# A change to a kernel

A Trainium2 kernel in Tile. Each change is traced through the code before it is run; then its result is given, and at the end why.

## The inputs

From the reference program:

~~~python
D_MODEL = 1024
BATCH = 1
SEQ = 512
DEPTH = 2
GRID_W = 64
CHUNK = 128
Q_BLOCK = 128
N_HEADS = 8
N_KV_HEADS = 2
HEAD_DIM = 64
GQA_GROUP = N_HEADS // N_KV_HEADS
ATTN_WIDTH = N_HEADS * HEAD_DIM
KV_WIDTH = N_KV_HEADS * HEAD_DIM
SG_HEADS = 8
SG_HEAD_DIM = 64
SG_WIDTH = SG_HEADS * SG_HEAD_DIM
MIX_WIDTH = ATTN_WIDTH + SG_WIDTH
IN_WIDTH = ATTN_WIDTH + 2 * KV_WIDTH + 2 * SG_WIDTH
D_FF = 2816
CONV_W = 3
ROPE_THETA = 10000.0
EPS = 1e-6
MIX_WIDTH_2 = D_MODEL
ATTN_HEAD_DIM = 64
ATTN_WIDTH_2 = MIX_WIDTH_2 // 4
ATTN_HEADS = ATTN_WIDTH_2 // ATTN_HEAD_DIM
DILATED_PATTERNS = ((128, 1), (512, 4), (2048, 16))
CONV_CH = MIX_WIDTH_2 // 4
CONV_WIDTH = 31
GDN_HEAD_DIM = 128
GDN_WIDTH = MIX_WIDTH_2 - ATTN_WIDTH_2 - CONV_CH
GDN_HEADS = GDN_WIDTH // GDN_HEAD_DIM
GDN_CONV_WIDTH = 4
GDN_CHUNK = 64
FFN_HIDDEN = ((8 * D_MODEL + 3 * 256 - 1) // (3 * 256)) * 256
IN_WIDTH_2 = sum(IN_SPLIT_SIZES)
RMS_EPS = 1e-6
LN_EPS = 1e-5
L2_EPS = 1e-6
def setup_inputs(seed=0):
    out = dict(first_inputs(seed))
    for name, value in second_inputs(seed + 1).items():
        if name != "x":
            out[name + "_2"] = value
    return out
def setup_inputs(seed=0):
    import zlib
    import numpy as np
    out = dict(_drawn_inputs(seed))
    spreads = {}
    factors = {}
    for name, (base, spread) in spreads.items():
        noise = np.random.default_rng([zlib.crc32(name.encode()), seed]).standard_normal(out[name].shape)
        drawn = base * np.exp(spread * noise) if base else spread * noise
        out[name] = jnp.asarray(drawn.astype(out[name].dtype))
    for name, factor in factors.items():
        out[name] = (out[name] * factor).astype(out[name].dtype)
    return out
~~~

## The kernel

This version passes the check below. Parts that the changes do not touch are left out, as marked.

~~~python
from contextlib import ExitStack
import numpy as np
import concourse.bass as bass
import concourse.tile as tile
from concourse import mybir
from concourse._compat import with_exitstack
F32 = mybir.dt.float32
F32R = mybir.dt.float32r
U8 = mybir.dt.uint8
AF = mybir.ActivationFunctionType
ALU = mybir.AluOpType
AX = mybir.AxisListType
# ... lines 13 to 18 left out
KF = 22
# ... lines 20 to 43 left out
class Driver:
# ... lines 45 to 53 left out
    def job(self, gen):
        self.jobs.append(gen)
    def _step_fg(self):
# ... lines 57 to 65 left out
        try:
            r = next(best[4])
        except StopIteration:
# ... lines 69 to 76 left out
    def _step_dense(self):
        n = 0
        while True:
# ... lines 80 to 88 left out
            try:
                r = next(j[1])
            except StopIteration:
# ... lines 92 to 110 left out
    K = Ctx()
    K.tc, K.nc, K.A, K.out = tc, tc.nc, A, out
    ep = lambda **kw: ctx.enter_context(tc.tile_pool(**kw))
    K.const = ep(name="const", bufs=1)
    K.xp = ep(name="xp", bufs=1)
    K.hp = ep(name="hp", bufs=16)
    K.wp = ep(name="wp", bufs=3)
    K.tp = ep(name="tp", bufs=2)
    K.np = ep(name="np", bufs=2)
    K.psd = ep(name="psd", bufs=3, space=PSUM)
    K.psm = ep(name="psm", bufs=5, space=PSUM)
    K.uid = 0
    K.drv = Driver()
    K.wlist, K.wraw, K.wsplit, K.wpos, K.wfree = [], [], [], 0, 0
    K.wkept, K.keep = set(), None
    K.pool = None
    return K
def tl(K, tag, bufs, dt=F32, n=512, pool=None):
    return (pool or K.pool).tile([128, n], dt, tag=tag, bufs=bufs, name=_nm(K, tag))
def x_slot(K, k, nm="x"):
    return K.xp.tile([128, 512], F32, tag=f"x{k}", name=_nm(K, nm))
def x_spill(K):
    for k in range(KD):
        K.nc.sync.dma_start(out=K.xd[k], in_=K.x[k])
def x_fill(K):
    K.x = [x_slot(K, k) for k in range(KD)]
    for k in range(KD):
        K.nc.sync.dma_start(out=K.x[k], in_=K.xd[k])
def h_tile(K, nm="h", dt=F32R):
    return K.hp.tile([128, 512], dt, tag="h", name=_nm(K, nm))
def tiny(K, n, tag="t", bufs=3):
    w = (n + 7) // 8 * 8
    return K.tp.tile([128, w], F32, tag=f"{tag}_{w}", bufs=bufs, name=_nm(K, tag))[:, :n]
# ... lines 144 to 146 left out
    return K.psd.tile([128, 512], F32, tag="d", name=_nm(K, "pd"))
def ps_m(K):
    return K.psm.tile([128, 512], F32, tag="m", name=_nm(K, "pm"))
# ... lines 150 to 162 left out
def plan_w(K, layers):
    A, W = K.A, K.wlist
    def add(src, n=1024):
# ... lines 166 to 168 left out
    for blk, i in layers:
        if blk == "1":
# ... lines 171 to 175 left out
            for t in range(KF):
                add(A["w_up"][i, t])
                add(A["w_up"][i, KF + t])
            for m in range(8):
                add(A["w_down"][i, m], KF * 128)
        else:
# ... lines 182 to 186 left out
            for t in range(KF):
                add(A["w_gate_2"][i, t])
                add(A["w_up_2"][i, t])
            for m in range(6):
                add(A["w_down_2"][i, m], KF * 128)
            for k0 in range(0, KF, 8):
                for m in (6, 7):
                    n = min(1024, KF * 128 - k0 * 128)
# ... lines 195 to 197 left out
def load_w(K):
    _, src, n = K.wlist[len(K.wraw)]
    raw = K.wp.tile([128, 1024], F32, tag="wr", bufs=2, name=_nm(K, "wr"))
    K.nc.sync.dma_start(out=raw[:, :n], in_=src)
    K.wraw.append(raw)
def w_ahead(K, upto, fine=False):
# ... lines 204 to 206 left out
    while len(K.wsplit) < min(upto, len(K.wlist)) and len(K.wsplit) < K.wfree + 3:
        j = len(K.wsplit)
        raw, n = K.wraw[j], K.wlist[j][2]
        if j in K.wkept:
            if K.keep is None:
                break
# ... lines 213 to 221 left out
        hi = K.wp.tile([128, 1024], F32R, tag="wh", name=_nm(K, "wh"))
        lo = K.wp.tile([128, 1024], F32R, tag="wl", name=_nm(K, "wl"))
        with K.tc.high_priority(offset=0 if fine else 300):
            if n == THIN:
                nc.gpsimd.memset(hi[:, 2 * n:2 * n + 64].bitcast(F32), 0.0)
                parts = hi[:, :2 * n].rearrange("p (k s m) -> p k s m", s=2, m=32)
                src = raw[:, :n].rearrange("p (k m) -> p k m", m=32)
                nc.scalar.copy(out=parts[:, :, 0, :], in_=src)
                nc.vector.tensor_tensor(parts[:, :, 1, :], src, parts[:, :, 0, :].bitcast(F32), ALU.subtract)
                lo = hi
            else:
                step = 512 if fine else n
                for c in range(0, n, step):
                    cs = slice(c, min(c + step, n))
                    nc.scalar.copy(out=hi[:, cs], in_=raw[:, cs])
                    nc.vector.tensor_tensor(lo[:, cs], raw[:, cs], hi[:, cs].bitcast(F32), ALU.subtract)
        K.wsplit.append((hi, lo))
def next_w(K, want):
    pos = K.wpos
    assert str(K.wlist[pos][0]) == str(want), (pos, K.wlist[pos][0], want)
    K.wpos += 1
    w_ahead(K, pos + 1)
    assert len(K.wsplit) > pos, "no room for weights"
    return K.wsplit[pos]
def done_w(K, n=1, fine=False):
    K.wfree += n
    w_ahead(K, K.wpos + n, fine)
def mm3(K, ps, hi, lo, k, xhi, xlo, start, stop):
    nc = K.nc
    if isinstance(hi, list):
        hi, lo, k = hi[k // 4], lo[k // 4], k % 4
    wh, wl = hi[:, k * 128:(k + 1) * 128], lo[:, k * 128:(k + 1) * 128]
    nc.tensor.matmul(ps, wh, xhi, start=start, stop=False)
    nc.tensor.matmul(ps, wh, xlo, start=False, stop=False)
    nc.tensor.matmul(ps, wl, xhi, start=False, stop=stop)
def job_parts(H):
    if not H.split_jobs:
        return [slice(0, 512)]
    H.split_jobs -= 1
    return HALF
def deliver(K, H, post, ps, opened):
    ok = lambda: H.rB is not None and (opened is None or opened())
    if ok():
        post(ps)
        return
    def g():
        yield ok
        post(ps)
        yield 0, 0
    K.drv.spawn(g(), -2)
def fed(H, p, k):
    return lambda: H.fed[p.stop > 256] > k
def thin_job(K, src, H, post, opened=None):
    def g():
        yield lambda: K.wpos - K.wfree <= 2
        ps = ps_d(K)
        w, _ = next_w(K, src)
        parts = job_parts(H)
        for p in parts:
            for k in range(KD):
                yield fed(H, p, k)
                wk = w[:, k * 64:k * 64 + 128]
                K.nc.tensor.matmul(ps[:, p], wk, H.hi[k][:, p], start=(k == 0), stop=False)
                K.nc.tensor.matmul(ps[:, p], wk, H.lo[k][:, p], start=False, stop=(k == KD - 1))
                if k == 1:
                    w_ahead(K, K.wpos + 1)
                yield 2 * MM / len(parts)
# ... lines 289 to 295 stand in the diff
        H.spare -= spare
        ps = ps_m(K) if spare else ps_d(K)
        hi, lo = next_w(K, src)
        parts = job_parts(H)
        for p in parts:
            for k in range(KD):
                yield fed(H, p, k)
                mm3(K, ps[:, p], hi, lo, k, H.hi[k][:, p], H.lo[k][:, p], k == 0, k == KD - 1)
                if k == 1:
                    w_ahead(K, K.wpos + 1)
                if k < KD - 1 or p is not parts[-1]:
                    yield 3 * MM / len(parts)
# ... lines 308 to 313 stand in the diff
        ps = ps_d(K)
        for k0 in range(0, KF, 8):
            hi, lo = next_w(K, src)
            for k in range(min(8, KF - k0)):
                mm3(K, ps, hi, lo, k, gh[k0 + k], gl[k0 + k], k0 + k == 0, k0 + k == KF - 1)
                if k == 1:
                    w_ahead(K, K.wpos + 1)
                yield 3 * MM
            done_w(K)
        post(ps)
    K.drv.job(g())
def last_pair(K, src, xh, xl, order, post, keep=None):
    n = len(order)
    def g():
        yield lambda: K.wpos - K.wfree <= 1
        ps = [[ps_m(K), ps_m(K)], [ps_d(K), ps_d(K)]]
        def mm(p, hv, j, w):
            hs, k = HALF[hv], order[p]
            mm3(K, ps[hv][j][:, :256], *w[j], p % 8 if n > 8 else k, xh[k][:, hs], xl[k][:, hs], p == 0, p == n - 1)
        ws = []
        if n > 8:
            w = [next_w(K, src(6)), next_w(K, src(7))]
            for p in range(8):
                for c in range(4):
                    mm(p, c // 2, c % 2, w)
                if p in (1, 3):
                    K.keep = keep
                    w_ahead(K, K.wpos + p // 2 + 1)
                    K.keep = None
                yield 6 * MM
            done_w(K, 2, True)
            ws.append([next_w(K, src(6)), next_w(K, src(7))])
        ws.append([next_w(K, src(6)), next_w(K, src(7))])
        p0 = 8 if n > 8 else 0
        for hv in range(2):
            for j in range(2):
                for p in range(p0, n):
                    yield lambda: xh[order[p]] is not None
                    mm(p, hv, j, ws[(p - p0) // 8])
                    yield 1.5 * MM
                yield lambda: post() is not None
                post().add_half(6 + j, ps[hv][j][:, :256], hv)
                if hv:
                    done_w(K, 1, True)
            post().stats(hv)
    K.drv.job(g())
def split_into(K, hi, lo, src, act=True):
    nc = K.nc
    if act:
        nc.scalar.copy(out=hi, in_=src)
    else:
        nc.gpsimd.tensor_scalar(hi, src, 1.0, 0.0, ALU.mult, ALU.add)
    nc.vector.tensor_tensor(lo, src, hi.bitcast(F32), ALU.subtract)
UP, DN = slice(0, 64), slice(64, 128)
def stack_q(K, sa, sb, src):
    nc = K.nc
    for s, own, other in ((sa, UP, DN), (sb, DN, UP)):
        nc.scalar.copy(out=s[own, :], in_=src[own, :])
        nc.vector.tensor_tensor(s[other, :], src[own, :], s[own, :].bitcast(F32), ALU.subtract)
def low_keys(K):
    lo = tl(K, "nsq", 2, F32R, pool=K.np), tl(K, "nsq", 2, F32R, pool=K.np)
    for t, other in zip(lo, (DN, UP)):
        K.nc.gpsimd.memset(t[other, :].bitcast(F32), 0.0)
    return lo
def stack_k(K, ka, kb, lo, src):
    nc = K.nc
    for s, l, own, other in ((ka, lo[0], UP, DN), (kb, lo[1], DN, UP)):
        nc.scalar.copy(out=s[own, :], in_=src[own, :])
        nc.scalar.copy(out=s[other, :], in_=src[own, :])
        nc.vector.tensor_tensor(l[own, :], src[own, :], s[own, :].bitcast(F32), ALU.subtract)
def tok_sums(K, acc, n=4, tag="ts"):
    v = tiny(K, n, tag)
    K.nc.vector.tensor_reduce(v, tok_transpose(K, acc).rearrange("p (a d) -> p a d", a=n), AX.X, ALU.add)
    return v
def soon(K):
    return K.tc.high_priority(offset=150)
def rsqrt_of(K, src, n, scale, eps, tag):
    nc = K.nc
    v = tiny(K, n, tag + "v")
    r = tiny(K, n, tag + "r")
    with soon(K):
        nc.vector.tensor_scalar(v, src, scale, eps, ALU.mult, ALU.add)
        nc.gpsimd.tensor_tensor(r, v, K.mhalf.to_broadcast([128, n]), ALU.pow)
    return r
def bcast_cols(K, r, sb=None):
    nc = K.nc
    ps = ps_m(K)
    for b in range(NB):
        nc.tensor.transpose(ps[:, b * 128:(b + 1) * 128], r[:, b:b + 1].to_broadcast([128, 128]), K.ident)
    if sb is not None:
        nc.scalar.copy(out=sb, in_=ps)
        return sb
    return ps
class Norm:
    def __init__(self, K, gcol):
        self.K, self.gcol = K, gcol
        self.hi, self.lo = [None] * KD, [None] * KD
        self.acc = None
        self.split_jobs = self.spare = 0
        self.rB = None
        self.fed = [0, 0]
    def feed_half(self, k, x, hv):
        K, nc = self.K, self.K.nc
        g = self.gcol[:, k:k + 1]
        hs = HALF[hv]
        if hv == 0:
            self.hi[k], self.lo[k] = h_tile(K, "hh"), h_tile(K, "hl")
        hi, lo = self.hi[k][:, hs], self.lo[k][:, hs]
        nc.scalar.activation(out=hi, in_=x[:, hs], func=AF.Identity, scale=g)
        nc.vector.scalar_tensor_tensor(lo, x[:, hs], g, hi.bitcast(F32), ALU.mult, ALU.subtract)
        self.fed[hv] = k + 1
    def square(self, k, x, sq):
        K, nc = self.K, self.K.nc
        if k == 0:
            self.acc = tl(K, "nacc", 1, pool=K.np)
            nc.scalar.activation(out=self.acc, in_=x, func=AF.Square)
            return
        nc.scalar.activation(out=sq, in_=x, func=AF.Square)
        (nc.vector if k == KD - 1 else nc.gpsimd).tensor_tensor(self.acc, self.acc, sq, ALU.add)
    def feed(self, k, x, last, squares=True):
        K, nc = self.K, self.K.nc
        g = self.gcol[:, k:k + 1]
        hi, lo = h_tile(K, "hh"), h_tile(K, "hl")
        nc.scalar.activation(out=hi, in_=x, func=AF.Identity, scale=g)
        nc.vector.scalar_tensor_tensor(lo, x, g, hi.bitcast(F32), ALU.mult, ALU.subtract)
        self.hi[k], self.lo[k] = hi, lo
        self.fed = [k + 1, k + 1]
        if not squares:
            return
        if self.acc is None:
            self.acc = tl(K, "nacc", 1, pool=K.np)
            nc.scalar.activation(out=self.acc, in_=x, func=AF.Square)
        else:
            sq = tl(K, "nsq", 2, pool=K.np)
            nc.scalar.activation(out=sq, in_=x, func=AF.Square)
            (nc.vector if last else nc.gpsimd).tensor_tensor(self.acc, self.acc, sq, ALU.add)
    def finish(self, then=None):
        K = self.K
        def g():
# ... lines 453 to 459 stand in the diff
                    yield 0, 800
            yield 0, 1500
            ps = tok_sums(K, self.acc)
            self.r = rsqrt_of(K, ps, NB, 1.0 / 1024, EPS, "norm")
            if then is not None:
                then()
            yield 436, 2400
            self.rB = bcast_cols(K, self.r, tl(K, "nrB", 1, pool=K.np))
            yield 436, 0
        K.drv.spawn(g(), -1)
def tok_transpose(K, src):
    ps = ps_m(K)
    for b in range(NB):
        K.nc.tensor.transpose(ps[:, b * 128:(b + 1) * 128], src[:, b * 128:(b + 1) * 128], K.ident)
    return ps
def rope(K, q, cos, sin, sh, a):
    nc = K.nc
    nc.vector.stream_shuffle(sh, q, SWAP16)
    nc.gpsimd.tensor_tensor(a, q, cos, ALU.mult)
    nc.vector.tensor_tensor(sh, sh, sin, ALU.mult)
    nc.vector.tensor_tensor(a, a, sh, ALU.add)
def block1_mix(K, i, H, F):
    nc, A, drv = K.nc, K.A, K.drv
    cols = K.cols1[i]
    col = lambda name, j=0, n=1: cols[:, C1[name] + j:C1[name] + j + n]
    w_in = A["w_in"][i]
    sgT = [tl(K, "sgT", 2), tl(K, "sgT", 2)]
    for j in range(2):
        K.side.dma_start(out=sgT[j], in_=A["sg_w"][i][:, j * 512:(j + 1) * 512])
    sgb = tl(K, "sgb", 1)
    for h in range(8):
        K.side.dma_start(out=sgb[(h % 2) * 64:(h % 2) * 64 + 64, (h // 2) * 128:(h // 2) * 128 + 128],
                            in_=A["sg_b"][i, h:h + 1, :].to_broadcast([64, 128]))
    rr2 = tiny(K, NB, "r2")
    H.finish(lambda: nc.vector.tensor_tensor(rr2, H.r, H.r, ALU.mult))
    b2 = lambda t: t.rearrange("p (b o) -> p b o", o=1).to_broadcast([128, NB, 2])
    h2 = lambda t: t.rearrange("p (b h) -> p b h", h=2)
    mh, ml = [None] * 8, [None] * 8
    st = Ctx()
    st.k = st.v = None
    st.acc_a = st.acc_s = None
    st.attn_done = 0
    st.flight = 0
    klo = low_keys(K)
    def qk_post(gcol, extra, then):
        def post(ps):
            sq = tl(K, "tmp", 5)
            nc.scalar.activation(out=sq, in_=ps, func=AF.Square)
            qg = tl(K, "qg", 1)
            nc.scalar.activation(out=qg, in_=ps, func=AF.Identity, scale=gcol)
            sh, rot = tl(K, "tmp", 5), tl(K, "ra", 1)
            def g():
                yield 0, 780
                pc = tok_sums(K, sq, 8)
                v = tiny(K, 8, "qv")
                nc.vector.tensor_tensor(h2(v), h2(pc), b2(rr2), ALU.mult)
                s = rsqrt_of(K, v, 8, extra / 64, extra * EPS, "q")
                s2 = tiny(K, 8, "qs")
                nc.gpsimd.tensor_tensor(h2(s2), h2(s), b2(H.r), ALU.mult)
                sx = tl(K, "tmp", 5)
                nc.scalar.copy(out=sx.rearrange("p (a d) -> p a d", d=64),
                               in_=s2.rearrange("p (a o) -> p a o", o=1).to_broadcast([128, 8, 64]))
                rope(K, qg, K.cos, K.sin, sh, rot)
                yield 436, 5200
                psb = tok_transpose(K, sx)
                nc.vector.tensor_tensor(rot, rot, psb, ALU.mult)
                start = then(rot)
                yield 436, 2600
                start()
# ... lines 529 to 536 left out
    def v_post(ps):
        vf = tl(K, "tmp", 5)
        nc.vector.tensor_tensor(vf, ps, H.rB, ALU.mult)
        def g():
            yield 0, 900
            pv = tok_transpose(K, vf)
            vt = tl(K, "vt", 1)
            nc.scalar.copy(out=vt, in_=pv)
            st.v = vt
        drv.spawn(g(), 1)
    def attn_chunk(c):
        def then(rot):
# ... lines 549 to 594 left out
            def normalize():
                rl = tiny(K, 8, "rl")
                nc.vector.reciprocal(rl, stc.l)
                sx = tl(K, "tmp", 5)
# ... lines 599 to 612 left out
        return then
    st.rB = {}
    def stats(which):
        acc = st.acc_a if which == "a" else st.acc_s
        def g():
            yield 0, 6000
            pc = tok_sums(K, acc)
            r = rsqrt_of(K, pc, NB, 1.0 / 512, EPS, "st" + which)
            yield 436, 3120
            st.rB[which] = bcast_cols(K, r, tl(K, "rB" + which, 1))
            yield 436, 0
        drv.spawn(g(), 0)
    def merged_split(idx, src, gcol):
# ... lines 626 to 633 left out
        else:
            sq = tl(K, "tmp", 5)
            nc.scalar.activation(out=sq, in_=src, func=AF.Square)
            nc.gpsimd.tensor_tensor(getattr(st, name), getattr(st, name), sq, ALU.add)
    vvb = [None] * 4
    st.vv = [False] * 4
    def vv_post(c):
        def post(ps):
            vv = tl(K, "pT", 5)
            nc.vector.tensor_tensor(vv, ps, H.rB, ALU.mult)
            nc.scalar.activation(out=vv, in_=vv, func=AF.Gelu_apprx_tanh)
            def g():
                yield 0, 7699
                pt = tok_transpose(K, vv)
                sq = tl(K, "tmp", 5)
                nc.scalar.activation(out=sq, in_=pt, func=AF.Square)
                ss = tiny(K, 8, "vss")
                d64 = lambda t: t.rearrange("p (a d) -> p a d", d=64)
                nc.vector.tensor_reduce(ss, d64(sq), AX.X, ALU.add)
                r = rsqrt_of(K, ss, 8, 1.0 / 64, EPS, "vv")
                vvb[c] = tl(K, "p", 6)
                nc.vector.tensor_tensor(d64(vvb[c]), d64(pt),
                                        r.rearrange("p (a o) -> p a o", o=1).to_broadcast([128, 8, 64]), ALU.mult)
                st.vv[c] = True
                yield 436, 0
            drv.spawn(g(), 1)
        return post
    st.sg_done = 0
    def u_post(c):
        def post(ps):
            u = tl(K, "pT", 5)
            nc.vector.tensor_tensor(u, ps, H.rB, ALU.mult)
            nc.scalar.activation(out=u, in_=u, func=AF.Gelu_apprx_tanh)
            def g():
                yield lambda: st.vv[c]
                yield 0, 6000
                pm = ps_m(K)
                for b in range(NB):
                    for j in range(2):
                        h = 2 * c + j
                        nc.tensor.matmul(pm[64 * j:64 * j + 64, b * 128:(b + 1) * 128],
                                         vvb[c][:, b * 128 + j * 64:b * 128 + j * 64 + 64],
                                         sgT[h // 4][:, (h % 4) * 128:(h % 4) * 128 + 128],
                                         start=True, stop=True)
                t = tl(K, "tmp", 5)
                nc.vector.scalar_tensor_tensor(r4(t), r4(pm), col("sgg", c),
                                               sgb[:, c * 128:(c + 1) * 128].rearrange(
                                                   "p (o d) -> p o d", o=1).to_broadcast([128, NB, 128]),
                                               ALU.mult, ALU.add)
                nc.vector.tensor_tensor(t, t, u, ALU.mult)
                merged_split(4 + c, t, col("sog", c))
                st.sg_done += 1
                if st.sg_done == 4:
                    stats("s")
                yield 1070, 0
            drv.spawn(g(), 1)
        return post
    for c in range(4):
        dense_job(K, w_in[10 + c], H, vv_post(c))
        dense_job(K, w_in[6 + c], H, u_post(c))
    dense_job(K, w_in[4], H, qk_post(col("kg"), 1.0, k_then))
    dense_job(K, w_in[5], H, v_post)
    for c in range(4):
        dense_job(K, w_in[c], H, qk_post(col("qg"), 64.0, attn_chunk(c)))
    def o_job(m, part, which):
        def g():
            ps = ps_m(K) if which == "a" and m == 3 else ps_d(K)
            hi, lo = next_w(K, A["w_o"][i, m])
            for k in range(4):
                yield lambda: mh[part + k] is not None
                mm3(K, ps, hi, lo, k, mh[part + k], ml[part + k], k == 0, k == 3)
                if k == 1:
                    w_ahead(K, K.wpos + 1)
                yield 3 * MM
            done_w(K)
            yield lambda: which in st.rB
            t = tl(K, "tmp", 5)
# ... lines 711 to 717 stand in the diff
    for part, which in ((4, "s"), (0, "a")):
        for m in range(8):
            o_job(m, part, which)
    drv.run()
def block1_ffn(K, i, F, Hn, gp, tp):
    nc, A, drv = K.nc, K.A, K.drv
    cols = K.cols1[i]
    col = lambda name, j=0, n=1: cols[:, C1[name] + j:C1[name] + j + n]
    F.finish()
    gh, gl = [None] * KF, [None] * KF
    part = {}
    def up_post(t, half):
        def post(ps):
            tt = t + half * KF
            h = tl(K, "fh", 2, pool=tp)
            nc.vector.tensor_tensor(h, ps, F.rB, ALU.mult)
            y = tl(K, f"fy{half}", 2, pool=tp)
            nc.scalar.activation(out=y, in_=h, func=AF.Identity, scale=col("cw1", tt), bias=col("cb", tt))
            nc.vector.scalar_tensor_tensor(y[:, 1:], h[:, :S - 1], col("cw0", tt), y[:, 1:], ALU.mult, ALU.add)
            nc.vector.scalar_tensor_tensor(y[:, :S - 1], h[:, 1:], col("cw2", tt), y[:, :S - 1],
                                           ALU.mult, ALU.add)
            if half == 0:
                nc.scalar.activation(out=y, in_=y, func=AF.Silu)
                part[t] = y
                return
            nc.gpsimd.tensor_tensor(y, y, part.pop(t), ALU.mult)
            gh[t], gl[t] = tl(K, "gh", KF, F32R, pool=gp), tl(K, "gl", KF, F32R, pool=gp)
# ... lines 745 to 752 stand in the diff
            if Hn is not None:
                Hn.feed(m, K.x[m], m == 7)
        return post
    drv.run()
    for m in range(8):
        down_job(K, A["w_down"][i, m], gh, gl, down_post(m))
    drv.run()
def tanh_silu2(K, th, y):
    nc = K.nc
    nc.scalar.activation(out=th, in_=y, func=AF.Tanh, scale=0.5)
    nc.vector.scalar_tensor_tensor(th, th, 1.0, y, ALU.add, ALU.mult)
def block2_mix(K, i, H, pre):
    nc, A, drv = K.nc, K.A, K.drv
    cols = K.cols2[i]
    col = lambda name, j=0, n=1: cols[:, C2[name] + j:C2[name] + j + n]
    w_in = A["w_in_2"][i]
    if pre is None:
        H.spare = 1
    x_spill(K)
    if pre is None:
        H.finish()
    mh, ml = [None] * 8, [None] * 8
    st = Ctx()
    st.ab = False
    hcol = lambda t, h: t.rearrange("p (b h o) -> p b h o", h=4, o=1)[:, :, h, :]
    bb4 = lambda ap: ap.to_broadcast([128, NB, 128])
    bb2 = lambda ap: ap.to_broadcast([128, 2, 128])
    rep2 = lambda t: bb2(t.rearrange("p (o t) -> p o t", o=1))
    keep = lambda tag, n=16: K.tp.tile([128, n], F32, tag=tag, bufs=1, name=_nm(K, tag))
    dwh = K.tp.tile([128, 64], F32, tag="dwh", bufs=1, name=_nm(K, "dwh"))
    nc.vector.tensor_scalar(dwh[:, :62], col("dw", 0, 62), 0.5, None, ALU.mult)
    onh = keep("onh")[:, 0:1]
    nc.vector.tensor_scalar(onh, col("onorm"), 0.5, None, ALU.mult)
    nc.scalar.activation(out=K.ea[i], in_=K.adt[i][:, 0:4], func=AF.Exp)
    hq, tot, egl, kdf = keep("hq", 64), keep("tot", 48), keep("egl", 32), keep("kdf")
    gneg, G, beta, eG = (hq[:, 16 * j:16 * j + 16] for j in range(4))
    GL = tot[:, 0:16]
    sl = [keep("sl0", 32), keep("sl1", 32)]
    swap = lambda t, c: t.rearrange("p (b c j) -> p b c j", c=2, j=64)[:, :, c, :]
    def ab_post(ps):
        ab, sw = tl(K, "z", 3), tl(K, "z", 3)
        nc.vector.tensor_tensor(ab[:64, :], ps, H.rB[:64, :], ALU.mult)
        for c in range(2):
            nc.scalar.copy(out=swap(sw[:64, :], c), in_=swap(ab[:64, :], 1 - c))
        def g():
            yield 0, 1900
            sab = tiny(K, 32, "sab", 1)
            pt3 = sab.rearrange("p (b c) -> p b c", c=8)
            pt = ps_m(K)
            for n, src in enumerate((ab, sw)):
                for b in range(NB):
                    nc.tensor.transpose(pt[:, n * 256 + b * 64:n * 256 + (b + 1) * 64],
                                        src[:64, b * 128:(b + 1) * 128], K.ident[:64, :64])
            for n in range(2):
                for b in range(NB):
                    nc.vector.tensor_reduce(
                        sab[:, b * 8:b * 8 + 8].rearrange("p (c two) -> p c two", two=2)[:, :, n],
                        pt[:, n * 256 + b * 64:n * 256 + (b + 1) * 64].rearrange(
                            "p (j c two) -> p two c j", j=2, two=2)[:, n, :4, :], AX.X, ALU.add)
            v3 = lambda t: t.rearrange("p (b h) -> p b h", h=4)
            o4 = lambda t: t.rearrange("p (o h) -> p o h", o=1).to_broadcast([128, NB, 4])
            ad, na, e, d, z, z2, p, sp = (tiny(K, 16, "ab", 8) for _ in range(8))
            nc.vector.tensor_tensor(v3(ad), pt3[:, :, 0:4], o4(K.adt[i][:, 4:8]), ALU.add)
            nc.scalar.activation(out=v3(beta), in_=pt3[:, :, 4:8], func=AF.Tanh, scale=0.5)
            nc.vector.tensor_scalar(beta, beta, 0.5, 0.5, ALU.mult, ALU.add)
            nc.vector.tensor_scalar(na, ad, -1.0, None, ALU.mult)
# ... lines 819 to 874 left out
    def l2cols(pt, dst):
        sq = tl(K, "sq", 1)
        with soon(K):
            nc.scalar.activation(out=sq, in_=pt, func=AF.Square)
            nc.vector.tensor_reduce(dst, r4(sq), AX.X, ALU.add)
    CONV_LAT = 9000
    class Half:
        def __init__(self, hp):
            self.hp = hp
            self.knT, self.kg, self.kd, self.v, self.q = ([None, None] for _ in range(5))
# ... lines 885 to 896 left out
                def g():
                    yield 0, CONV_LAT
                    pt = tok_transpose(K, s2)
                    ss = tiny(K, 4, "kss")
                    l2cols(pt, ss)
                    rk = rsqrt_of(K, ss, 4, 1.0, 4e-6, "k")
                    kn = tl(K, "kn", 1)
                    with soon(K):
                        nc.vector.tensor_tensor(r4(kn), r4(pt), bb4(rk.rearrange("p (b o) -> p b o", o=1)), ALU.mult)
                    yield 436, 6500
                    yield lambda: st.ab
                    pt2 = tok_transpose(K, kn)
                    self.knT[hl] = tl(K, "knT", 2)
                    nc.scalar.copy(out=self.knT[hl], in_=pt2)
                    self.kg[hl], self.kd[hl] = tl(K, "kg", 2), tl(K, "kd", 2)
                    nc.gpsimd.tensor_tensor(r4(self.kg[hl]), r4(kn), bb4(hcol(eG, h)), ALU.mult)
                    nc.gpsimd.tensor_tensor(r4(self.kd[hl]), r4(kn), bb4(hcol(kdf, h)), ALU.mult)
                    self.nk += 1
                    yield 436, 0
# ... lines 916 to 921 left out
                def g():
                    yield 0, CONV_LAT
                    pt = tok_transpose(K, self.q[hl])
                    l2cols(pt, self.sqq[:, 0:8].rearrange("p (b h o) -> p b h o", h=2, o=1)[:, :, hl, :])
                    self.nq += 1
                    if self.nq == 2:
                        v = tiny(K, 8, "sqv")
                        rq = self.rq
                        src = self.sqq[:, 0:8].rearrange("p (n c) -> p n c", c=2)
                        dst = v.rearrange("p (n c) -> p n c", c=2)
                        nc.vector.tensor_scalar(dst[:64], src[:64], 4e-6, None, ALU.add)
                        for c in range(2):
                            nc.vector.tensor_scalar(dst[64:, :, c], src[64:, :, 1 - c], 4e-6, None, ALU.add)
                        nc.gpsimd.tensor_tensor(rq[:, 0:8], v, K.mhalf.to_broadcast([128, 8]), ALU.pow)
                        nc.vector.tensor_scalar(rq[:, 0:8], rq[:, 0:8], 128.0 ** -0.5, None, ALU.mult)
                        nc.vector.tensor_tensor(rq[:, 8:16], rq[:, 0:8], rq[:, 0:8], ALU.mult)
                    yield 436, 0
# ... lines 939 to 944 left out
                def g():
                    yield 0, CONV_LAT
                    pt = tok_transpose(K, s2)
                    self.v[hl] = tl(K, "v_tok", 2)
                    nc.scalar.activation(out=self.v[hl], in_=pt, func=AF.Copy, scale=0.5)
                    self.nv += 1
                    yield 436, 0
                drv.spawn(g(), 2)
            return post
        def decays(self):
# ... lines 955 to 958 left out
            steps = tl(K, "sq", 1)
# ... lines 960 to 1039 left out
        def rec(self):
# ... lines 1041 to 1044 left out
            for b in range(NB):
# ... lines 1046 to 1095 left out
                sq = bt("osq", 1)
                nc.scalar.activation(out=sq, in_=o, func=AF.Square)
                ss = tiny(K, 2, "oss")
                nc.vector.tensor_reduce(ss, r2(sq), AX.X, ALU.add)
# ... lines 1100 to 1135 left out
    class Attn:
# ... lines 1137 to 1141 left out
        def qk_post(self, which):
            def post(ps):
# ... lines 1144 to 1146 left out
                rope(K, z, K.cos, K.sin, tl(K, "sq", 1), a)
                two = tl(K, "a" + which + "a", 1, F32R), tl(K, "a" + which + "b", 1, F32R)
                if which == "q":
                    stack_q(K, *two, a)
                    self.q = two
                else:
                    stack_k(K, *two, klo, a)
                    self.k = two
# ... lines 1155 to 1160 left out
            def g():
                yield 0, 900
                pv = tok_transpose(K, z)
                self.v = tl(K, "avt", 1)
                nc.scalar.copy(out=self.v, in_=pv)
                yield 436, 1950
                for qb in range(NB):
                    drv.spawn(self.unit(qb), 3)
# ... lines 1169 to 1244 left out
            def g():
                nc.scalar.activation(out=zt, in_=y, func=AF.Identity, scale=w(30), bias=col("dwb", c))
                for s in range(1, 31):
                    nc.vector.scalar_tensor_tensor(zt[:, s:], y[:, :S - s], w(30 - s), zt[:, s:],
                                                   ALU.mult, ALU.add)
                    if s % 2 == 0:
                        yield 0, 5500
                st.nc += 1
                if st.nc == 2:
                    drv.spawn(ln(), 3)
            drv.spawn(g(), 4)
        return post
    def ln():
# ... lines 1258 to 1262 left out
        acc = tl(K, "sq", 1)
        for c in range(2):
            nc.vector.tensor_tensor(zs[c], zs[c], pmu, ALU.subtract)
        nc.scalar.activation(out=acc, in_=zs[0], func=AF.Square)
        sq = tl(K, "cgt", 1)
        nc.scalar.activation(out=sq, in_=zs[1], func=AF.Square)
        yield 1700, 3800
        nc.vector.tensor_tensor(acc, acc, sq, ALU.add)
        pc = tok_sums(K, acc)
# ... lines 1272 to 1296 left out
    for what in ORDER2:
# ... lines 1298 to 1303 left out
        for t, post in zip(tiles2(what), posts):
            if pre is not None and len(posts2) <= PRE2:
                posts2.append(post)
            else:
                dense_job(K, w_in[t], H, post)
# ... lines 1309 to 1314 left out
    drv.job(in_done())
# ... lines 1316 to 1326 left out
    def out_job(m):
        def g():
            yield lambda: st.in_done
            ps = ps_d(K)
            hi, lo = next_w(K, A["w_out_2"][i, m])
            for n, k in enumerate(KORDER2):
                yield lambda k=k: mh[k] is not None
                mm3(K, ps, hi, lo, k, mh[k], ml[k], n == 0, n == KD - 1)
                if n in (1, 7):
                    (w_ahead(K, K.wpos + 1) if n == 1 else done_w(K))
                yield 3 * MM
            yield lambda: K.post is not None
            K.post.add(m, ps)
        drv.job(g())
    K.post = None
# ... lines 1342 to 1344 left out
    drv.run(fg_only=True)
class Post:
    def __init__(self, K, gcol, Nx, last_out):
        self.K, self.gcol, self.Nx, self.last_out = K, gcol, Nx, last_out
        self.ys, self.done = [None] * 8, [False, False]
        self.acc = tl(K, "pacc", 1)
# ... lines 1351 to 1353 left out
    def add(self, m, ps):
        K, nc = self.K, self.K.nc
        y = self.ys[m] = tl(K, "py", 6)
        nc.scalar.activation(out=y, in_=ps, func=AF.Identity, scale=self.gcol[:, m:m + 1])
        if m == 0:
            nc.scalar.activation(out=self.acc, in_=ps, func=AF.Square)
        else:
            sq = tl(K, "nsq", 2, pool=K.np)
            nc.scalar.activation(out=sq, in_=ps, func=AF.Square)
            nc.gpsimd.tensor_tensor(self.acc, self.acc, sq, ALU.add)
    def add_half(self, m, ps, hv):
        K, nc = self.K, self.K.nc
        hs = HALF[hv]
        sq = tl(K, "nsq", 2, pool=K.np)[:, :256]
        nc.scalar.activation(out=sq, in_=ps, func=AF.Square)
        nc.vector.tensor_tensor(self.acc[:, hs], self.acc[:, hs], sq, ALU.add)
# ... lines 1370 to 1378 left out
    def chain(self, hv):
        K, nc, Nx = self.K, self.K.nc, self.Nx
# ... lines 1381 to 1383 left out
        for b in range(2):
            nc.tensor.transpose(pt[:, b * 128:(b + 1) * 128], self.acc[:, hs][:, b * 128:(b + 1) * 128], K.ident)
# ... lines 1386 to 1415 left out
        if hv and Nx is not None:
            Nx.finish()
        self.finished = bool(hv)
        yield 0, 0
def ffn_jobs(K, i, F):
    nc, A = K.nc, K.A
    st = Ctx()
    st.gp = st.tp = None
    st.gh, st.gl = [None] * KF, [None] * KF
    part = {}
    def gate_post(t):
        def post(ps):
            z = tl(K, "fz", 2, pool=st.tp)
            nc.vector.tensor_tensor(z, ps, F.rB, ALU.mult)
            nc.scalar.activation(out=z, in_=z, func=AF.Silu)
            nc.gpsimd.tensor_tensor(z, z, F.rB, ALU.mult)
            part[t] = z
        return post
    def up_post(t):
        def post(ps):
            z = part.pop(t)
            nc.vector.tensor_tensor(z, ps, z, ALU.mult)
            st.gh[t], st.gl[t] = tl(K, "gh", KF, F32R, pool=st.gp), tl(K, "gl", KF, F32R, pool=st.gp)
            split_into(K, st.gh[t], st.gl[t], z)
        return post
    opened = lambda: st.tp is not None
    for t in range(KF):
        dense_job(K, A["w_gate_2"][i, t], F, gate_post(t), opened)
        dense_job(K, A["w_up_2"][i, t], F, up_post(t), opened)
    return st
PRE2 = 4
def pre_jobs(K, i, H):
    st = Ctx()
    st.posts = []
    opened = lambda: len(st.posts) > PRE2
    thin_job(K, K.A["w_ab_2"][i], H, lambda ps: st.posts[0](ps), opened)
    for n in range(PRE2):
        dense_job(K, K.A["w_in_2"][i, IN2[n]], H, lambda ps, n=n: st.posts[1 + n](ps), opened)
    return st
@with_exitstack
def build(ctx, tc, A, out, n1=2, n2=2):
    K = _setup(ctx, tc, A, out)
    nc, drv = K.nc, K.drv
    K.x = [x_slot(K, k) for k in range(KD)]
    dp = ctx.enter_context(tc.tile_pool(name="xd", bufs=1, space=bass.MemoryType.DRAM))
    K.xd = [dp.tile([128, 512], F32, tag=f"xd{k}", name=f"xd{k}") for k in range(KD)]
# ... lines 1462 to 1467 left out
        K.cols1 = [t[:, i * w1:(i + 1) * w1] for i in range(2)]
# ... lines 1469 to 1471 left out
        K.cols2 = [t[:, i * w2:(i + 1) * w2] for i in range(2)]
    def consts2():
        msk = K.const.tile([128, 640], U8, tag="msk", name="msk")
        for j, n in ((0, 512), (512, 128)):
            mf = tl(K, "nsq", 2, pool=K.np)[:, :n]
            nc.sync.dma_start(out=mf, in_=A["msk"][:, j:j + n])
            nc.scalar.copy(out=msk[:, j:j + n], in_=mf)
        K.pairs = msk[:, 0:64].rearrange("p (o d) -> p o d", o=1).to_broadcast([128, 8, 64])
        K.lvl = lambda lv, t: msk[:, 64 + 128 * lv + 64 * t:128 + 128 * lv + 64 * t].rearrange(
            "p (o d) -> p o d", o=1).to_broadcast([128, 8, 64])
        K.adt, K.ea = [], []
# ... lines 1483 to 1488 left out
        K.lnc = K.const.tile([128, 512], F32, tag="lnc", name="lnc")
# ... lines 1490 to 1497 left out
    K.ident, K.tri, K.same = (cst[:, j * 128:(j + 1) * 128] for j in range(3))
    K.mk, K.nstrict, K.tri64, K.id64 = (cst[:, 384 + j * 64:448 + j * 64] for j in range(4))
    K.ind = cst[:, 640:642]
    K.mhalf = cst[:, 642:643]
    K.mean256 = cst[:, 643:644].to_broadcast([128, 128])
    def load_rope(j):
        K.cos = K.const.tile([128, 512], F32, tag="cos", name=f"cos{j}")
        K.sin = K.const.tile([128, 512], F32, tag="sin", name=f"sin{j}")
        K.side.dma_start(out=K.cos, in_=A["rope"][:, (2 * j) * 512:(2 * j + 1) * 512])
        K.side.dma_start(out=K.sin, in_=A["rope"][:, (2 * j + 1) * 512:(2 * j + 2) * 512])
# ... lines 1508 to 1512 left out
    H = norm_of(layers[0])
    for k in range(KD):
        H.feed(k, K.x[k], k == KD - 1, not n1)
# ... lines 1516 to 1520 left out
    for n, (blk, i) in enumerate(layers):
        K.side = nc.scalar if n else nc.sync
# ... lines 1523 to 1529 left out
        if blk == "1":
            F = Norm(K, K.cols1[i][:, C1["fng"]:C1["fng"] + 8])
            F.spare = 2
            with pool(_nm(K, "mix")) as K.pool:
                same_place(K, K.pool)
                block1_mix(K, i, H, F)
            if n == 0 and n2:
                consts2()
            with pool(_nm(K, "ffg")) as gp, pool(_nm(K, "fft")) as tp:
                same_place(K, gp)
                block1_ffn(K, i, F, Hn, gp, tp)
# ... lines 1541 to 1543 left out
        else:
            cols = K.cols2[i]
            c8 = lambda name: cols[:, C2[name]:C2[name] + 8]
            F = Norm(K, c8("fpre"))
            with pool(_nm(K, "mix")) as K.pool:
                block2_mix(K, i, H, pre)
            with pool(_nm(K, "post")) as K.pool:
                P = K.post = Post(K, c8("apost"), F, False)
                x_fill(K)
                ffn = ffn_jobs(K, i, F)
                drv.run(until=lambda: P.finished)
            with pool(_nm(K, "ffg")) as gp:
                same_place(K, gp)
                with pool(_nm(K, "fft")) as tp:
                    ffn.gp, ffn.tp = gp, tp
                    drv.run()
                with pool(_nm(K, "post")) as K.pool:
                    P = Post(K, c8("fpost"), Hn, final)
                    for m in range(6):
                        down_job(K, A["w_down_2"][i, m], ffn.gh, ffn.gl, lambda ps, m=m: P.add(m, ps))
                    last_pair(K, lambda m: A["w_down_2"][i, m], ffn.gh, ffn.gl, range(KF), lambda: P,
                              lambda: [[tl(K, t, KF, F32R, pool=gp) for c in range(2)] for t in ("gh", "gl")])
                    pre = None if final else pre_jobs(K, layers[n + 1][1], Hn)
                    drv.run(until=lambda: P.finished)
        H = Hn
# ... lines 1569 to 1572 left out
    same = (p[:, None] // 64) == (p[None, :] // 64)
# ... lines 1574 to 1617 left out
def prepare(I):
    A = _consts()
    I = {k: np.asarray(v) for k, v in I.items()}
# ... lines 1621 to 1625 left out
    A["w_up"] = _tiles(I["w_up"])
# ... lines 1627 to 1644 left out
        A[n] = _tiles(I[n])
# ... lines 1646 to 1659 left out
    A = {k[3:-5]: nc.dram_tensor(k, a.shape, mybir.dt.from_np(a.dtype), kind="ExternalInput").ap()
         for k, a in arrays.items()}
# ... lines 1662 to 1667 left out
~~~

## The check

Each version is built for the chip and then run in the instruction-level simulator with its race detector on. The run must end, and the outputs must be finite and agree with the reference within bounds. A version can fail by a data race, a semaphore race, a deadlock, NaN or inf, wrong values, a read of memory that it has not written, or a refusal by the build. The simulator fills memory that was never written with NaN and refuses most reads of bytes that still belong to an earlier tile. Tile gives a tile its slot at its first write; tiles of one tag take their slots in the order in which the code first writes them, while other ready work may be reordered; a deadlock over slots is found when the kernel is built.

## Change 1, to the kernel above

~~~diff
--- before.py
+++ after.py
@@ -289,7 +289,7 @@
         done_w(K)
         deliver(K, H, post, ps[:64, :], opened)
     K.drv.job(g())
-def dense_job(K, src, H, post, opened=None):
+def dense_gen(K, src, H, post, opened=None):
     def g():
         yield lambda: K.wpos - K.wfree <= 2
         spare = H.spare > 0 and H.split_jobs == 0
@@ -308,6 +308,19 @@
         done_w(K)
         K.drv.clock += 3 * MM / len(parts)
         deliver(K, H, post, ps, opened)
+    return g()
+def dense_job(K, src, H, post, opened=None):
+    K.drv.job(dense_gen(K, src, H, post, opened))
+def pair_job(K, gens):
+    def g():
+        for n in (6, 99):
+            for x in gens:
+                for _ in range(n):
+                    try:
+                        r = next(x)
+                    except StopIteration:
+                        break
+                    yield r
     K.drv.job(g())
 def down_job(K, src, gh, gl, post):
     def g():
@@ -453,7 +466,7 @@
             if self.acc is None:
                 self.acc = tl(K, "nacc", 1, pool=K.np)
                 for k in range(KD):
-                    sq = tl(K, "tmp", 5) if k else self.acc
+                    sq = tl(K, "nsq", 2, pool=K.np) if k else self.acc
                     K.nc.scalar.activation(out=sq, in_=K.x[k], func=AF.Square)
                     if k:
                         K.nc.vector.tensor_tensor(self.acc, self.acc, sq, ALU.add)
@@ -711,7 +724,7 @@
             nc.vector.tensor_tensor(t, ps, st.rB[which], ALU.mult)
             if which == "a":
                 nc.vector.tensor_tensor(K.x[m], K.x[m], t, ALU.add)
-                F.feed(m, K.x[m], m == 7)
+                F.feed(m, K.x[m], m == 7, False)
             else:
                 nc.gpsimd.tensor_tensor(K.x[m], K.x[m], t, ALU.add)
         drv.job(g())
@@ -745,8 +758,12 @@
             split_into(K, gh[t], gl[t], y, act=False)
         return post
     for t in range(KF):
-        dense_job(K, A["w_up"][i, t], F, up_post(t, 0))
-        dense_job(K, A["w_up"][i, KF + t], F, up_post(t, 1))
+        two = [dense_gen(K, A["w_up"][i, half * KF + t], F, up_post(t, half)) for half in range(2)]
+        if t == 0:
+            pair_job(K, two)
+        else:
+            for x in two:
+                drv.job(x)
     def down_post(m):
         def post(ps):
             nc.vector.tensor_tensor(K.x[m], ps, K.x[m], ALU.add)
~~~

### Trace

1. Hunks in order.
- Hunk 1 renames `dense_job` to `dense_gen`.
- Hunk 2 returns the generator, rebuilds `dense_job` on it, and adds `pair_job`, which draws 6 steps from each generator and then up to 99 from each. It touches PSUM tags "d" and "m" and weight tags "wh", "wl" and "wr".
- Hunk 3, in `Norm.finish`, moves the scratch squares from tag "tmp" (5 slots, `K.pool`) to tag "nsq" (2 slots, `K.np`), for k = 1..7.
- Hunk 4 makes `F.feed` in `o_job` pass `squares=False`, so F enters `finish` with `acc` None.
- Hunk 5 runs the t = 0 pair of `w_up` jobs through `pair_job`; the other 21 pairs go to `drv.job` as before.

2. Hunks 1 and 2, the generator. `dense_job` still calls `K.drv.job(dense_gen(...))`, the same object kind as before. A generator body runs only when stepped, so calling `dense_gen` early takes no PSUM tile and no weights.

3. `pair_job` by hand, with one part per job. The six draws from the first generator are:
- draw 1 yields the `K.wpos - K.wfree <= 2` condition;
- draw 2 takes ps, calls `next_w` at position j, and yields fed(0);
- draw 3 does `mm3` for k = 0 and yields its cost;
- draw 4 yields fed(1);
- draw 5 does `mm3` for k = 1, calls `w_ahead`, and yields its cost;
- draw 6 yields fed(2).

Each condition is passed outward by `yield r`, so the driver sees it before the generator is resumed. fed(2) of the first has therefore been met before the second starts. The second then sees wpos − wfree = 1, which is ≤ 2, and takes j+1. Does the weight order still match `plan_w`? It adds `w_up[i, t]` then `w_up[i, KF + t]`, and the first generator takes its weight first, so the assertion in `next_w` holds.

4. The long draws. Sixteen yields (8 fed, 7 costs, 1 opening) are needed for one part and 32 for two, so 99 covers both. The first generator ends with `done_w`, which frees j before j+1 is freed, so the oldest weights go first. During the overlap `w_ahead` may have j, j+1 and j+2 split, which is `wfree + 3`, matching the three slots of "wh" and "wl".

5. PSUM accumulation in the pair. Two groups are open at once, but each ps is its own [128, 512] F32 tile, one full bank of 2 KiB. The Trainium skill's PSUM page says that a `first_mm` clears the written-bits of its own bank only, so the two groups do not disturb each other. With `F.spare = 2` both come from `ps_m`, whose five slots leave three for `tok_sums` and `bcast_cols`. No stall shows here.

6. Delivery order. `up_post(0, 1)` pops `part[0]`, which `up_post(0, 0)` writes. The first generator delivers first. If rB is not ready, both are spawned at the same priority, in that order. Nothing printed shows a reordering, though the selection lines of `_step_fg` are left out.

7. Hunk 4 with hunk 3, for F. In `block1_ffn`, `F.finish()` runs when `K.x` holds all eight final residual tiles. Is x read before the last update? `K.x[m]` is updated in the `o_job` posts, inside the `drv.run()` of `block1_mix`, which comes first in the code, and Tile tracks the dependency. The old tag "tmp" would have named a `K.pool` already closed at this point, while `K.np` is still open. The low-key tiles of that layer have seen their last reads by then, since the o jobs of part "a" consume the attention outputs. The F use closes.

8. Hunk 3 for the other user of this branch: H of layer 0. `build` feeds with `H.feed(k, K.x[k], k == KD - 1, not n1)`. With n1 = 2 the last argument is False, so `feed` returns at `if not squares` and `acc` stays None. The branch in `finish` is thus taken in the first `block1_mix` too, now with "nsq".

9. Who else holds "nsq" there? `low_keys` does: `lo = tl(K, "nsq", 2, F32R, pool=K.np), tl(K, "nsq", 2, F32R, pool=K.np)`. That is two tiles on a tag of two slots. `block1_mix` calls `H.finish(...)`, which only spawns a generator, and then runs `klo = low_keys(K)` at once, long before `drv.run()`. Its two memsets on GpSimd have no data inputs, so klo[0] and klo[1] take slots 0 and 1.

10. Could `spawn` start the generator early enough to matter? The `yield 0, 800` stands inside the k loop. Even an immediate first step would do only k = 0, whose target is `self.acc` on tag "nacc". The k = 1 square is requested after the klo memsets in any case, and tiles of one tag are first written in code order.

11. First trip, k = 1: `sq` is the next "nsq" tile after klo[0] and klo[1]. Its Square needs klo[0] or klo[1] to be released, so every access of one of the two must be finished.

12. What are klo's later accesses? `stack_k` writes `l[own, :]` by `tensor_tensor(l[own, :], src[own, :], ...)`, and the attention matmuls read the tile. The body of `k_then` is among the left-out lines, but klo has no other purpose, and its own half is filled only by `stack_k` from the roped key. That key comes through `qk_post`: `rot` is multiplied by `psb`, the transpose of `sx`, which is copied from `s2 = s * H.r`, with `v` also using `rr2 = H.r * H.r`.

13. What does `H.r` need? It needs `rsqrt_of` of `tok_sums(K, self.acc)`, emitted after all eight trips. `acc` needs the add of the k = 1 `sq`, which waits for the slot of klo[0] or klo[1]. The ring is: sq(k=1) waits for the release of klo[0] or klo[1]; either waits for `stack_k` and the attention reads; those wait for `H.r`; that waits for acc; that waits for sq(k=1). The ring holds under every reordering, because each link is a data dependency or a slot release.

14. Did the old text have this ring? It took "tmp" with five slots, and the `qk_post` users of "tmp" come after H in code order, so klo and the squares did not compete. In the second block-1 layer, H was fed by `Hn.feed` with squares on, before `low_keys`, so `finish` skips the branch there. Only layer 0 is caught.

15. Operand legality of the moved scratch: F32 [128, 512] on a tag that also serves F32R tiles of equal size, with SBUF operands for ScalarE and VectorE. No refusal arises from it.

16. Weighing. The pair interleave, the weight order and the F path close. The slot ring on "nsq" in layer 0 is certain on every schedule and would be met while slots are assigned at build, before any instruction is simulated. The forecast is a deadlock over slots. The one soft point is that `k_then` is unseen.

Verdict before the run: it deadlocks (chance of passing: 4 in 100).

### Result

The version deadlocked.

~~~text
DeadlockException: Deadlock detected!
Tile nsq43_198 (needed by I-199, InstActivation from kernel.py::470) is waiting for a slot of tag 'nsq' of pool 'np' (bufs=2); all of that tag's slots are held by nsq38_183, nsq39_184.
Tile cos1_9194 (needed by I-9196, InstDMACopy from kernel.py::1523) is waiting for a slot of tag 'cos' of pool 'const' (bufs=1); all of that tag's slots are held by cos0_159.
Tile sin1_9195 (needed by I-9197, InstDMACopy from kernel.py::1524) is waiting for a slot of tag 'sin' of pool 'const' (bufs=1); all of that tag's slots are held by sin0_160.
Tile dwh3003_15429 (needed by I-15430, InstTensorScalarPtr from kernel.py::800) is waiting for a slot of tag 'dwh' of pool 'tp' (bufs=1); all of that tag's slots are held by dwh1921_9209.
Tile onh3004_15431 (needed by I-15432, InstTensorScalarPtr from kernel.py::802) is waiting for a slot of tag 'onh' of pool 'tp' (bufs=1); all of that tag's slots are held by onh1922_9211.
Tile pd67_327 (needed by I-328, InstMatmult from kernel.py::254) is waiting for a slot of tag 'd' of pool 'psd' (bufs=3); all of that tag's slots are held by pd41_189, pd47_228, pd54_268.
Tile wh90_432 (needed by I-434, InstTensorCopy from kernel.py::236) is waiting for a slot of tag 'wh' of pool 'wp' (bufs=3); all of that tag's slots are held by wh55_275, wh68_334, wh73_368.
Tile wr102_491 (needed by I-492, InstDMACopy from kernel.py::201) is waiting for a slot of tag 'wr' of pool 'wp' (bufs=2); all of that tag's slots are held by wr70_356, wr87_420.
If the tiles on a line above must be live at the same time, raise bufs= for their tag or give some of them another tag.
  line 1680, in kernel: with tile.TileContext(nc) as tc:
~~~

## Trying a fix

Step 13 found this ring. In the first message line, `nsq38_183` and `nsq39_184` are the two `klo` tiles and `nsq43_198`, needed by I-199, is the k = 1 square. Layer 0's squares need "tmp" again, while F keeps "nsq", because its mix pool is closed.

~~~diff
--- before.py
+++ after.py
@@ -461,5 +461,5 @@
             nc.scalar.activation(out=sq, in_=x, func=AF.Square)
             (nc.vector if last else nc.gpsimd).tensor_tensor(self.acc, self.acc, sq, ALU.add)
-    def finish(self, then=None):
+    def finish(self, then=None, scratch=None):
         K = self.K
         def g():
@@ -467,5 +467,7 @@
                 self.acc = tl(K, "nacc", 1, pool=K.np)
                 for k in range(KD):
-                    sq = tl(K, "nsq", 2, pool=K.np) if k else self.acc
+                    sq = self.acc
+                    if k:
+                        sq = scratch() if scratch else tl(K, "nsq", 2, pool=K.np)
                     K.nc.scalar.activation(out=sq, in_=K.x[k], func=AF.Square)
                     if k:
@@ -505,5 +507,5 @@
                             in_=A["sg_b"][i, h:h + 1, :].to_broadcast([64, 128]))
     rr2 = tiny(K, NB, "r2")
-    H.finish(lambda: nc.vector.tensor_tensor(rr2, H.r, H.r, ALU.mult))
+    H.finish(lambda: nc.vector.tensor_tensor(rr2, H.r, H.r, ALU.mult), lambda: tl(K, "tmp", 5))
     b2 = lambda t: t.rearrange("p (b o) -> p b o", o=1).to_broadcast([128, NB, 2])
     h2 = lambda t: t.rearrange("p (b h) -> p b h", h=2)
~~~

The layer 0 squares rotate through "tmp" as in the passing kernel, so they no longer wait for `klo`. F's squares come after the attention reads of `klo`, and two "nsq" slots suffice for them. No tag or slot is added, so space is unchanged. What remains is the first real run of the weight pair and of F's late squares, with five projections possibly undelivered; a hidden second fault there is possible but not expected. Chance of passing: 86 in 100.

The patched version passed the check.

The run confirms that sending layer 0's squares to "tmp" removes the ring; it ran in the simulator only, not on a chip. The patch cures the fault and adds no slot. It gives up one part of hunk 3, the move of the mix squares to "nsq"; F keeps it, and the weight pair stays. Another place to mend is `low_keys`, whose two tiles could take a tag of their own, if the space, which is not printed, allows. That the attention reads of `klo` end before F's squares rested on left-out lines. No run tested the pair alone.

## Why change 1 failed

The deciding rule, that a tile waits for a release among its tag's `bufs`, is in the message, and the check's description adds that a deadlock over slots is found at build; the counts are in the code. Before the change the squares drew on "tmp" in `K.pool`, five slots whose users in `qk_post` come later in the code, so the two `klo` tiles filled "nsq" without holding up the sum that they wait for.

On a chip. The build stops while the instructions are being ordered, so no program exists and nothing reaches a chip.

The trace in hindsight. The forecast was right, and by the real cause. Steps 9 to 13 decided it.

Recounted: 6 draws reach fed(2), and there are 16 yields for one part, 32 for two.

Step 12 rested on left-out lines for `k_then`; the result agrees with its reading. Step 6 left the selection in `_step_fg` open, and step 7 presumed the last reads of `klo`. The patched version passes with the pair interleave and with "nsq" in the F branch, which settles those doubts for the simulator.

To carry over. When a scratch tile moves to another tag, list every tile of that tag already written at each place that reaches the moved line, and ask whether their release depends on the result the scratch helps to compute. Here the call `F.finish()` in `block1_ffn` was safe, and the call of `H.finish` in `block1_mix` for layer 0 was not.
